# A change to a kernel

A Trainium2 kernel in Tile. Each change is traced through the code before it is run; then its result is given, and at the end why.

## The inputs

From the reference program:

~~~python
D_MODEL = 2048
BATCH = 1
SEQ = 512
DEPTH = 2
N_MIXERS = 2
NORM_EPS = 1e-6
ATT_HEADS = 16
ATT_HEAD_DIM = 128
ATT_WIDTH = ATT_HEADS * ATT_HEAD_DIM
IDX_HEADS = 16
IDX_HEAD_DIM = 64
TOPK_MAX = 256
Q_BLOCK = 128
A_IN = 4 * ATT_WIDTH + IDX_HEADS * IDX_HEAD_DIM + IDX_HEAD_DIM + IDX_HEADS
REL_BUCKETS = 32
REL_MAX_DIST = 128
SSM_EXPAND = 2
SSM_INNER = SSM_EXPAND * D_MODEL
SSM_HEAD_DIM = 64
SSM_HEADS = SSM_INNER // SSM_HEAD_DIM
SSM_GROUPS = 8
SSM_STATE = 128
SSM_CONV = 4
SSM_CHUNK = 128
SSM_CONV_CH = SSM_INNER + 2 * SSM_GROUPS * SSM_STATE
B_IN = SSM_INNER + SSM_CONV_CH + SSM_HEADS
N_A_LAYERS = (DEPTH + N_MIXERS - 1) // N_MIXERS
N_B_LAYERS = DEPTH // N_MIXERS
kernel_name = "hybrid_dsa_ssd_interleaved"
_drawn_inputs = setup_inputs
def setup_inputs(seed: int = 0) -> dict:
    key = jax.random.key(seed)
    ks = jax.random.split(key, 16)
    f32 = jnp.float32
    x = jax.random.normal(ks[0], (BATCH, SEQ, D_MODEL), f32)
    norm_w = 1.0 + 0.02 * jax.random.normal(ks[1], (DEPTH, D_MODEL), f32)
    a_w_in = jax.random.normal(ks[2], (N_A_LAYERS, D_MODEL, A_IN), f32) * D_MODEL ** -0.5
    a_w_out = jax.random.normal(ks[3], (N_A_LAYERS, ATT_WIDTH, D_MODEL), f32) * ATT_WIDTH ** -0.5
    rel_bias = 0.5 * jax.random.normal(ks[4], (REL_BUCKETS, ATT_HEADS), f32)
    b_w_in = jax.random.normal(ks[5], (N_B_LAYERS, D_MODEL, B_IN), f32) * D_MODEL ** -0.5
    b_conv_w = jax.random.normal(ks[6], (N_B_LAYERS, SSM_CONV, SSM_CONV_CH), f32) * SSM_CONV ** -0.5
    b_conv_b = 0.01 * jax.random.normal(ks[7], (N_B_LAYERS, SSM_CONV_CH), f32)
    dt0 = jnp.exp(jax.random.uniform(ks[8], (N_B_LAYERS, SSM_HEADS), f32,
                                     math.log(1e-3), math.log(1e-1)))
    b_dt_bias = dt0 + jnp.log(-jnp.expm1(-dt0))
    b_a_log = jnp.log(jax.random.uniform(ks[9], (N_B_LAYERS, SSM_HEADS), f32, 1.0, 16.0))
    b_d = 1.0 + 0.1 * jax.random.normal(ks[10], (N_B_LAYERS, SSM_HEADS), f32)
    b_norm_w = 1.0 + 0.02 * jax.random.normal(ks[11], (N_B_LAYERS, SSM_INNER), f32)
    b_w_out = jax.random.normal(ks[12], (N_B_LAYERS, SSM_INNER, D_MODEL), f32) * SSM_INNER ** -0.5
    final_norm_w = 1.0 + 0.02 * jax.random.normal(ks[13], (D_MODEL,), f32)
    return {"x": x, "norm_w": norm_w, "a_w_in": a_w_in, "a_w_out": a_w_out, "rel_bias": rel_bias,
            "b_w_in": b_w_in, "b_conv_w": b_conv_w, "b_conv_b": b_conv_b, "b_dt_bias": b_dt_bias,
            "b_a_log": b_a_log, "b_d": b_d, "b_norm_w": b_norm_w, "b_w_out": b_w_out,
            "final_norm_w": final_norm_w}
def setup_inputs(seed=0):
    import zlib
    import numpy as np
    out = dict(_drawn_inputs(seed))
    spreads = {}
    factors = {'b_conv_b': 5.589, 'b_norm_w': 4.043, 'final_norm_w': 2.774}
    for name, (base, spread) in spreads.items():
        noise = np.random.default_rng([zlib.crc32(name.encode()), seed]).standard_normal(out[name].shape)
        drawn = base * np.exp(spread * noise) if base else spread * noise
        out[name] = __import__('jax').numpy.asarray(drawn.astype(out[name].dtype))
    for name, factor in factors.items():
        out[name] = (out[name] * factor).astype(out[name].dtype)
    return out
~~~

## The kernel

This version passes the check below.

~~~python
import math
from collections import deque
from contextlib import ExitStack
import numpy as np
import concourse.bass as bass
import concourse.tile as tile
from concourse import mybir
from concourse._compat import with_exitstack
F32 = mybir.dt.float32
F32R = mybir.dt.float32r
AF = mybir.ActivationFunctionType
ALU = mybir.AluOpType
AX = mybir.AxisListType.X
P = 128
S = 512
D = 2048
KD = D // P
NB = S // P
HA = 16
HI = 64
TOPK = 128
EPS = 1e-6
INNER = 4096
KI = INNER // P
HB = 64
G = 8
STATE = 128
LEAD = 3
HOP = 2
NEG = -1e30
FILL = -1e37
GONE = -3e38
C_NW0, C_NW1, C_FW, C_BNW, C_CW, C_CB, C_D = 0, 16, 32, 48, 80, 272, 320
NCOLS = 352
@with_exitstack
def kernel_body(
    ctx: ExitStack,
    tc: tile.TileContext,
    xT: bass.AP,
    wa: bass.AP,
    wav: bass.AP,
    wai: bass.AP,
    wao: bass.AP,
    wb: bass.AP,
    wbd: bass.AP,
    wbo: bass.AP,
    cols_in: bass.AP,
    heads_in: bass.AP,
    rel_in: bass.AP,
    onehot_in: bass.AP,
    outT: bass.AP,
):
    nc = tc.nc
    ve, sc, te, gp, sy = nc.vector, nc.scalar, nc.tensor, nc.gpsimd, nc.sync
    const = ctx.enter_context(tc.tile_pool(name="const", bufs=1))
    raw_pool = ctx.enter_context(tc.tile_pool(name="raw", bufs=2))
    slots = ctx.enter_context(tc.tile_pool(name="slots", bufs=90))
    small = ctx.enter_context(tc.tile_pool(name="small", bufs=24))
    banks = ctx.enter_context(tc.tile_pool(name="banks", bufs=8, space=bass.MemoryType.PSUM))
    dram = ctx.enter_context(tc.tile_pool(name="dram", bufs=1, space=bass.MemoryType.DRAM))
    ctx.enter_context(tc.manual_schedule())
    def T(name, dt=F32):
        return slots.tile([P, S], dt, tag="u", name=name)
    def SM(name, n=4):
        return small.tile([P, 4], F32, tag="sm", name=name)[:, :n]
    def PS(name):
        return banks.tile([P, S], F32, tag="s", name=name)
    def f(ap):
        return ap.bitcast(F32)
    def mul(out, a, b):
        ve.tensor_tensor(out=out, in0=a, in1=b, op=ALU.mult)
    def add(out, a, b):
        ve.tensor_tensor(out=out, in0=a, in1=b, op=ALU.add)
    def sub(out, a, b):
        ve.tensor_tensor(out=out, in0=a, in1=b, op=ALU.subtract)
    def split(hi, lo, src):
        sc.copy(out=hi, in_=src)
        yield HOP
        sub(lo, src, f(hi))
    def split_scaled(name, src, col):
        hi, lo = T(name + "h", F32R), T(name + "l", F32R)
        sc.activation(out=hi, in_=src, func=AF.Copy, scale=col)
        yield HOP
        ve.scalar_tensor_tensor(out=lo, in0=src, scalar=col, in1=f(hi), op0=ALU.mult, op1=ALU.subtract)
        return hi, lo
    cols = const.tile([P, NCOLS], F32, name="cols")
    heads = const.tile([HB, 2], F32, name="heads")
    sy.dma_start(out=cols, in_=cols_in)
    ve.tensor_scalar(out=cols[:, C_CW:C_D], in0=cols[:, C_CW:C_D], scalar1=0.5, scalar2=None, op0=ALU.mult)
    def col(base, k):
        return cols[:, base + k : base + k + 1]
    ones = const.tile([P, P], F32, name="ones")
    ident = const.tile([P, P], F32, name="ident")
    tri = const.tile([P, P], F32, name="tri")
    cmax = const.tile([P, P], F32, name="cmax")
    m0 = const.tile([P, P], F32, name="m0")
    ve.memset(ones, 1.0)
    ve.memset(cmax, 3e38)
    ve.memset(m0, 0.0)
    gp.affine_select(out=ident, in_=ones, pattern=[[1, P]], compare_op=ALU.is_equal, fill=0.0,
                     base=0, channel_multiplier=-1)
    gp.affine_select(out=tri, in_=ones, pattern=[[1, P]], compare_op=ALU.is_ge, fill=0.0,
                     base=0, channel_multiplier=-1)
    gp.affine_select(out=cmax, in_=cmax, pattern=[[-1, P]], compare_op=ALU.is_ge, fill=FILL,
                     base=0, channel_multiplier=1)
    gp.affine_select(out=m0, in_=m0, pattern=[[-1, P]], compare_op=ALU.is_ge, fill=NEG,
                     base=0, channel_multiplier=1)
    rbc = const.tile([P, S], F32, name="rbc")
    rcol = const.tile([P, 4], F32, name="rcol")
    qscale = const.tile([P, 4], F32, name="qscale")
    iwc = const.tile([P, NB, HA], F32, name="iwc")
    dt_tok = const.tile([P, NB, HB], F32, name="dt_tok")
    naloc = const.tile([P, NB, HB], F32, name="naloc")
    dtd = const.tile([P, 2, HB], F32, name="dtd")
    negA = const.tile([HB, 1], F32, name="negA")
    threads = []
    now = [0]
    def spawn(gen, delay=1):
        threads.append([now[0] + delay, gen])
    def run(gen):
        if gen is not None:
            spawn(gen, 0)
            step_threads()
    def step_threads():
        for th in list(threads):
            while th[0] <= now[0]:
                try:
                    th[0] = now[0] + max(next(th[1]) or 1, 1)
                except StopIteration:
                    threads.remove(th)
                    break
    class Dense:
        def __init__(self, src, ncol, nk, operand, evac, t0=0, t1=S, packed=False, early=None,
                     order=None, keep=(), given=None):
            self.order = list(order or range(nk // 4))
            self.keep, self.given = keep, given
            self.src, self.ncol, self.nk, self.operand, self.evac = src, ncol, nk, operand, evac
            self.t0, self.t1, self.packed, self.early = t0, t1, packed, early
            self.raw = {}
            self.w = {}
        def load(self, c, eng=sy):
            r = raw_pool.tile([P, 16 * P], F32, tag="raw", name="raw")
            src = self.src if self.nk == 16 else self.src[c]
            eng.dma_start(out=r[:, : 16 * self.ncol], in_=src.rearrange("p k j -> p (k j)"))
            n = 4 * self.ncol
            for u in range(4):
                self.raw[4 * c + u] = r[:, u * n : (u + 1) * n]
        def load_unit(self, u, eng):
            r = T("rawu")
            eng.dma_start(out=r, in_=self.src[:, 4 * u : 4 * u + 4].rearrange("p k j -> p (k j)"))
            self.raw[u] = r
        def split_hi(self, u):
            n = 4 * self.ncol
            if self.given and u in self.given.keep:
                return
            if self.packed:
                w = T("wp", F32R).rearrange("p (k j) -> p k j", k=4)
                self.w[u] = [w[:, :, : self.ncol], w[:, :, self.ncol : 2 * self.ncol], w[:, :, : 2 * self.ncol]]
            else:
                self.w[u] = [T(nm, F32R)[:, :n].rearrange("p (k j) -> p k j", k=4) for nm in ("wh", "wl")]
            sc.copy(out=self.w[u][0], in_=self.raw[u].rearrange("p (k j) -> p k j", k=4))
        def split_lo(self, u):
            if self.given and u in self.given.keep:
                return
            hi, lo = self.w[u][:2]
            sub(lo, self.raw.pop(u).rearrange("p (k j) -> p k j", k=4), f(hi))
        def mm(self, u, kk):
            first = u == self.order[0] and kk == 0
            if first:
                self.acc = PS("acc")
            ts, m = slice(self.t0, self.t1), self.ncol
            out = self.acc[:, : self.t1 - self.t0]
            held = self.given.w if self.given and u in self.given.keep else self.w
            w = [a[:, kk] for a in held[u]]
            k = 4 * u + kk
            xh, xl = self.operand(k)
            last = u == self.order[-1] and kk == 3
            if self.packed:
                te.matmul(out[: 2 * m], w[2], xh[:, ts], start=first, stop=last, skip_group_check=True)
                te.matmul(out[:m], w[0], xl[:, ts], start=False, stop=last, skip_group_check=True)
            else:
                te.matmul(out[:m], w[0], xh[:, ts], start=first, stop=False)
                te.matmul(out[:m], w[0], xl[:, ts], start=False, stop=False)
                te.matmul(out[:m], w[1], xh[:, ts], start=False, stop=last)
            if kk == 3 and u not in self.keep:
                del held[u]
            if last:
                run(self.evac(out if self.packed else out[:m]))
    class TokenMajor:
        given, early = None, None
        def __init__(self, src, operand, evac):
            self.src, self.operand, self.evac, self.nk = src, operand, evac, 64
            self.raw, self.w = {}, {}
        def load(self, c, eng=sy):
            r = raw_pool.tile([P, 16 * P], F32, tag="raw", name="raw")
            eng.dma_start(out=r, in_=self.src[c].rearrange("p k j -> p (k j)"))
            for u in range(4):
                self.raw[4 * c + u] = r[:, u * S : (u + 1) * S]
        def split_hi(self, u):
            self.w[u] = [T("wh", F32R), T("wl", F32R)]
            sc.copy(out=self.w[u][0], in_=self.raw[u])
        def split_lo(self, u):
            sub(self.w[u][1], self.raw.pop(u), f(self.w[u][0]))
        def mm(self, u, b):
            if u == 0 and b == 0:
                self.acc = [PS("acc") for _ in range(NB)]
            wh, wl = self.w[u]
            xh, xl = self.operand(u)
            bs, out = slice(b * P, (b + 1) * P), self.acc[b]
            te.matmul(out, xh[:, bs], wh, start=u == 0, stop=False)
            te.matmul(out, xh[:, bs], wl, start=False, stop=False)
            te.matmul(out, xl[:, bs], wh, start=False, stop=u == 15)
            if b == NB - 1:
                del self.w[u]
            if u == 15:
                run(self.evac(out, b))
    tiles = []
    units = []
    hooks = {}
    def dense(src, ncol, nk, operand, evac, **kw):
        d = Dense(src, ncol, nk, operand, evac, **kw)
        tiles.append(d)
        if d.early is None:
            for u in d.order:
                units.append((d, u))
        return d
    def at_unit(idx, fn):
        hooks.setdefault(idx, []).append(fn)
    def rms_chain(acc, count, want_cols, done):
        ss = PS("ss")
        for b in range(NB):
            te.matmul(ss[:, b : b + 1], acc[:, b * P : (b + 1) * P], ones[:, 0:1], start=True, stop=True)
        r = yield from rsqrt_cols(ss[:, :4], count)
        yield 4
        bc = PS("bc")
        for b in range(NB):
            te.matmul(bc[:, b * P : (b + 1) * P], r[:, b : b + 1].to_broadcast([P, P]), ident,
                      start=True, stop=True)
        ve.tensor_copy(out=rbc, in_=bc)
        if want_cols:
            ve.tensor_copy(out=rcol, in_=r)
        if done:
            done()
    def rsqrt_cols(ss, count):
        n = ss.shape[1]
        v, r, t = SM("v", n), SM("r", n), SM("t", n)
        ve.tensor_scalar(out=v, in0=ss, scalar1=1.0 / count, scalar2=EPS, op0=ALU.mult, op1=ALU.add)
        sc.activation(out=t, in_=v, func=AF.Sqrt)
        yield HOP
        ve.reciprocal(out=r, in_=t)
        mul(t, v, r)
        mul(t, t, r)
        ve.tensor_scalar(out=t, in0=t, scalar1=-0.5, scalar2=1.5, op0=ALU.mult, op1=ALU.add)
        mul(r, r, t)
        return r
    class SquareSum:
        def __init__(self):
            self.acc = None
        def push(self, x):
            q = T("sq")
            sc.activation(out=q, in_=x, func=AF.Square)
            yield HOP
            if self.acc is None:
                self.acc = q
            else:
                add(self.acc, self.acc, q)
    xf, xhl = {}, {}
    def load_x(k, eng):
        xf[k] = T("x")
        eng.dma_start(out=xf[k], in_=xT[k])
    def prep_x(k):
        xhl[k] = yield from split_scaled("x", xf[k], col(C_NW0, k))
    opA = lambda k: xhl[k]
    sum0 = SquareSum()
    def square_x():
        for k in range(KD):
            yield from sum0.push(xf.pop(k))
            yield 1
        yield 4
        yield from rms_chain(sum0.acc, D, True, after_rms0)
    def after_rms0():
        ve.tensor_scalar(out=qscale, in0=rcol, scalar1=P ** -0.5, scalar2=None, op0=ALU.mult)
    bias_scr = dram.tile([HA, P * 385], F32, name="bias_scr")
    def bias_setup():
        rel, oh = T("rel"), T("oh")
        sy.dma_start(out=rel[:32, :HA], in_=rel_in)
        sy.dma_start(out=oh[:32, :384], in_=onehot_in)
        yield 16
        r = PS("r")
        te.matmul(r[:HA, :384], rel[:32, :HA], oh[:32, :384], start=True, stop=True)
        rs, c0 = T("rs"), SM("c0", 1)
        ve.tensor_copy(out=c0[:HA], in_=r[:HA, 0:1])
        ve.tensor_scalar(out=rs[:HA, :384], in0=r[:HA, :384], scalar1=c0[:HA], scalar2=None, op0=ALU.subtract)
        dst = bias_scr.rearrange("h (p m) -> h p m", m=385)[:, :, 0:384]
        sy.dma_start(out=dst, in_=rs[:HA, None, :384].to_broadcast([HA, P, 384]))
    def bias_load(h):
        b = T("bias")
        src = bias_scr[h : h + 1, 127 : 127 + P * 384]
        src = src.rearrange("o (p m) -> (o p) m", m=384)[:, 0:256]
        sy.dma_start(out=b[:, :256], in_=src)
        return b[:, :256]
    iqhl = {}
    ikhl = []
    score = {}
    sel = {}
    def evac_iq(t):
        def go(ps):
            a, b = T("iqa", F32R), T("iqb", F32R)
            for q, h, l in ((a, slice(0, HI), slice(HI, P)), (b, slice(HI, P), slice(0, HI))):
                sc.copy(out=q[h, :384], in_=ps[h])
                yield HOP
                sub(q[l, :384], ps[h], f(q[h, :384]))
            iqhl[t] = (a, b)
        return go
    def evac_idx(ps):
        ik, iw = T("ik"), T("iw")
        mul(ik[:HI], ps[:HI], rbc[:HI])
        mul(iw[HI : HI + HA], ps[HI : HI + HA], rbc[HI : HI + HA])
        hi, lo = T("ikh", F32R), T("ikl", F32R)
        yield 1
        yield from split(hi[:HI], lo[:HI], ik[:HI])
        sy.dma_start(out=f(hi[HI:]), in_=f(hi[:HI]))
        sy.dma_start(out=f(lo[HI:]), in_=f(lo[:HI]))
        ikhl.extend([hi, lo])
        spawn(index_thread(iw), 14)
    def index_thread(iw):
        pt = PS("iwt")
        for b in range(NB):
            te.transpose(pt[:, b * HA : (b + 1) * HA], iw[HI : HI + HA, b * P : (b + 1) * P],
                         ident[HI : HI + HA, HI : HI + HA])
        ve.tensor_tensor(out=iwc, in0=pt[:, : NB * HA].rearrange("p (b h) -> p b h", h=HA),
                         in1=rcol[:, :, None].to_broadcast([P, NB, HA]), op=ALU.mult)
        ve.tensor_scalar(out=iwc, in0=iwc, scalar1=(HA * HI) ** -0.5, scalar2=None, op0=ALU.mult)
        yield 1
        hi, lo = ikhl
        pend = None
        for i in range(1, NB):
            w = (i + 1) * P
            s = T("score")
            score[i] = s
            for h in range(HA):
                q = iqhl[h // 2][h % 2]
                r = slice((h % 2) * HI, (h % 2 + 1) * HI)
                qs = slice((i - 1) * P, i * P)
                ps = PS("dots")
                te.matmul(ps[:, :w], q[:, qs], hi[:, :w], start=True, stop=False)
                te.matmul(ps[:, :w], q[r, qs], lo[r, :w], start=False, stop=True)
                rl = T("relu")
                yield 1
                sc.activation(out=rl[:, :w], in_=ps[:, :w], func=AF.Relu)
                yield HOP
                if h == 0:
                    ve.tensor_scalar(out=s[:, :w], in0=rl[:, :w], scalar1=iwc[:, i, h : h + 1], scalar2=None,
                                     op0=ALU.mult)
                else:
                    ve.scalar_tensor_tensor(out=s[:, :w], in0=rl[:, :w], scalar=iwc[:, i, h : h + 1],
                                            in1=s[:, :w], op0=ALU.mult, op1=ALU.add)
            dg = s[:, i * P : w]
            ve.tensor_tensor(out=dg, in0=dg, in1=cmax, op=ALU.min)
            spawn(topk_thread(i, w))
        iqhl.clear()
        ikhl.clear()
    def topk_thread(i, w):
        s = score.pop(i)
        for r in range(TOPK // 8):
            m8 = small.tile([P, 8], F32, tag="m8", name="m8")
            ve.max(out=m8, in_=s[:, :w])
            ve.match_replace(out=s[:, :w], in_to_replace=m8, in_values=s[:, :w], imm_value=GONE)
            yield i + 1
        ve.tensor_scalar(out=s[:, :w], in0=s[:, :w], scalar1=-2e38, scalar2=NEG, op0=ALU.is_gt, op1=ALU.mult)
        sel[i] = s
    silu_g, o_wait, og, oghl = {}, {}, {}, {}
    qhl, khl, vhl, bias_t = {}, {}, {}, {}
    def silu_from(ps, out):
        zr, t = T("zr"), T("th")
        ve.scalar_tensor_tensor(out=zr, in0=ps, scalar=0.5, in1=rbc, op0=ALU.mult, op1=ALU.mult)
        yield 1
        sc.activation(out=t, in_=zr, func=AF.Tanh)
        yield HOP
        ve.scalar_tensor_tensor(out=out, in0=t, scalar=1.0, in1=zr, op0=ALU.add, op1=ALU.mult)
    def evac_g(h):
        def go(ps):
            s = T("silug")
            yield from silu_from(ps, s)
            if h in o_wait:
                o = o_wait.pop(h)
                mul(o, o, s)
                og[h] = o
            else:
                silu_g[h] = s
        return go
    def evac_q(h):
        def go(ps):
            hi, lo = T("qh", F32R), T("ql", F32R)
            bias_t[h] = bias_load(h)
            yield from split(hi, lo, ps)
            qhl[h] = (hi, lo)
        return go
    def evac_k(h):
        def go(ps):
            kf, hi, lo = T("kf"), T("kh", F32R), T("kl", F32R)
            mul(kf, ps, rbc)
            yield 1
            yield from split(hi, lo, kf)
            khl[h] = (hi, lo)
            spawn(head_thread(h), 3)
        return go
    def evac_v(grp):
        def go(ps, b):
            hi, lo = T("vh", F32R), T("vl", F32R)
            vhl[grp, b] = (hi, lo)
            sc.activation(out=hi, in_=ps, func=AF.Copy, scale=rcol[:, b : b + 1])
            yield HOP
            ve.scalar_tensor_tensor(out=lo, in0=ps, scalar=rcol[:, b : b + 1], in1=f(hi), op0=ALU.mult,
                                    op1=ALU.subtract)
        return go
    def head_thread(h):
        qh, ql = qhl.pop(h)
        kh, kl = khl.pop(h)
        bias = bias_t.pop(h)
        la, lb, lc = T("la"), T("lb"), T("lc")
        prob = {3: la, 0: lb[:, :P], 2: lb[:, P:], 1: lc[:, : 2 * P]}
        pb = None
        for grp in ((3,), (2, 0), (1,)):
            ps = PS("sps")
            for i in grp:
                w = (i + 1) * P
                o = ps[:, P:] if i == 2 else ps[:, :w]
                qs = slice(i * P, w)
                te.matmul(o, qh[:, qs], kh[:, :w], start=True, stop=False)
                te.matmul(o, qh[:, qs], kl[:, :w], start=False, stop=False)
                te.matmul(o, ql[:, qs], kh[:, :w], start=False, stop=True)
            yield 2
            for i in grp:
                w = (i + 1) * P
                o = ps[:, P:] if i == 2 else ps[:, :w]
                l = prob[i]
                nm, sm = SM("nm", 1), SM("sm", 1)
                ve.scalar_tensor_tensor(out=l[:, :w], in0=o, scalar=qscale[:, i : i + 1],
                                        in1=(sel[i][:, :w] if i else m0), op0=ALU.mult, op1=ALU.add)
                if i:
                    add(l[:, w - 2 * P : w], l[:, w - 2 * P : w], bias)
                else:
                    add(l[:, :P], l[:, :P], bias[:, P:])
                yield 1
                ve.tensor_reduce(out=nm, in_=l[:, :w], op=ALU.max, axis=AX, negate=True)
                yield 1
                sc.activation(out=l[:, :w], in_=l[:, :w], func=AF.Exp, bias=nm, accum_out=sm)
                yield HOP
                ve.reciprocal(out=sm, in_=sm)
                ve.tensor_scalar(out=l[:, :w], in0=l[:, :w], scalar1=sm, scalar2=None, op0=ALU.mult)
            yield 1
        yield 2
        pt = {}
        for grp in ((0,), (1, 3), (2,)):
            ps = PS("ptp")
            n = 0
            hi, lo = T("pth", F32R), T("ptl", F32R)
            for j in grp:
                for i in range(j, NB):
                    te.transpose(ps[:, n + (i - j) * P : n + (i - j + 1) * P],
                                 prob[i][:, j * P : (j + 1) * P], ident)
                w = (NB - j) * P
                pt[j] = (hi[:, n : n + w], lo[:, n : n + w])
                n += w
            yield 2
            yield from split(hi[:, :n], lo[:, :n], ps[:, :n])
            yield 1
        yield 3
        o = PS("av")
        for j in range(NB):
            hs = slice((h % 4) * P, (h % 4 + 1) * P)
            vh, vl = vhl[h // 4, j]
            ph, pl = pt[j]
            te.matmul(o[:, j * P :], vh[:, hs], ph, start=j == 0, stop=False, skip_group_check=True)
            te.matmul(o[:, j * P :], vh[:, hs], pl, start=False, stop=False, skip_group_check=True)
            te.matmul(o[:, j * P :], vl[:, hs], ph, start=False, stop=j == NB - 1, skip_group_check=True)
            if h % 4 == 3:
                del vhl[h // 4, j]
        res = T("og")
        yield 2
        if h in silu_g:
            mul(res, o, silu_g.pop(h))
            og[h] = res
        else:
            sc.copy(out=res, in_=o)
            o_wait[h] = res
    def og_convert_thread():
        for h in range(HA):
            while h not in og:
                yield 1
            x = og.pop(h)
            hi, lo = T("ogh", F32R), T("ogl", F32R)
            yield from split(hi, lo, x)
            oghl[h] = (hi, lo)
        sel.clear()
    x1_scr = dram.tile([KD, P, S], F32, name="x1_scr")
    xres, x1hl = {}, {}
    sum1 = SquareSum()
    def res_load(src, j):
        xres[j] = T("xres")
        sy.dma_start(out=xres[j], in_=src[j])
    def evac_oa(j):
        def go(ps):
            x1 = xres.pop(j)
            add(x1, x1, ps)
            sy.dma_start(out=x1_scr[j], in_=x1)
            if j + 2 < KD:
                res_load(xT, j + 2)
            if j < KD - 1:
                yield 1
            x1hl[j] = yield from split_scaled("x1", x1, col(C_NW1, j))
            yield from sum1.push(x1)
            if j == KD - 1:
                oghl.clear()
                spawn(rms_chain(sum1.acc, D, False, None), 8)
        return go
    r_scr = dram.tile([HB, 768], F32, name="r_scr")
    dt_ready = [False]
    def evac_dt(ps):
        H = slice(0, HB)
        v, v2 = T("dtv")[H], T("dtl")[H]
        sc.copy(out=v2, in_=ps[HB:])
        yield HOP
        add(v, v2, ps[H])
        mul(v, v, rbc[H])
        yield 2
        ve.tensor_scalar(out=v, in0=v, scalar1=heads[:, 0:1], scalar2=None, op0=ALU.add)
        a, u, z, w, pz = T("a")[H], T("uu")[H], T("z")[H], T("w")[H], T("pz")[H]
        yield 1
        sc.activation(out=a, in_=v, func=AF.Abs)
        yield 1
        sc.activation(out=u, in_=a, func=AF.Exp, scale=-1.0)
        yield HOP
        ve.tensor_scalar(out=z, in0=u, scalar1=2.0, scalar2=None, op0=ALU.add)
        for c in range(2 * NB):
            yield 2
            ve.reciprocal(out=w[:, c * 64 : (c + 1) * 64], in_=z[:, c * 64 : (c + 1) * 64])
        yield 2
        mul(z, u, w)
        mul(w, z, z)
        yield 2
        ve.tensor_scalar(out=pz, in0=w, scalar1=1.0 / 15, scalar2=1.0 / 13, op0=ALU.mult, op1=ALU.add)
        for c in (11, 9, 7, 5, 3, 1):
            mul(pz, pz, w)
            ve.tensor_scalar(out=pz, in0=pz, scalar1=1.0 / c, scalar2=None, op0=ALU.add)
            yield 3
        mul(pz, pz, z)
        ve.tensor_scalar(out=v, in0=v, scalar1=0.0, scalar2=None, op0=ALU.max)
        yield 3
        dt = T("dt")[H]
        ve.scalar_tensor_tensor(out=dt, in0=pz, scalar=2.0, in1=v, op0=ALU.mult, op1=ALU.add)
        sc.activation(out=negA, in_=heads[:, 1:2], func=AF.Exp)
        yield HOP
        ve.tensor_scalar(out=negA, in0=negA, scalar1=-1.0, scalar2=None, op0=ALU.mult)
        ad, one = a, u
        ve.tensor_scalar(out=ad, in0=dt, scalar1=negA, scalar2=None, op0=ALU.mult)
        ve.memset(one, 1.0)
        yield 3
        scans = []
        for c in range(NB):
            t = T("scan")[H]
            n = S - c * P
            ve.tensor_tensor_scan(out=t[:, :n], data0=one[:, :n], data1=ad[:, c * P :], initial=0.0,
                                  op0=ALU.mult, op1=ALU.add)
            scans.append(t)
            yield 2
        r0, r1, r2, r3 = scans
        for o, src in ((0, r0[:, : 2 * P]), (256, r2[:, : 2 * P]), (512, r1[:, :P]), (640, r3[:, :P])):
            sy.dma_start(out=r_scr[:, o : o + src.shape[1]], in_=src)
        yield 8
        pt = PS("dtp")
        for c in range(NB):
            te.transpose(pt[:, c * HB : (c + 1) * HB], dt[:, c * P : (c + 1) * P], ident[H, H])
            te.transpose(pt[:, 256 + c * HB : 256 + (c + 1) * HB], scans[c][:, :P], ident[H, H])
        yield 2
        ve.tensor_copy(out=dt_tok, in_=pt[:, :256].rearrange("p (c h) -> p c h", h=HB))
        ve.tensor_scalar(out=naloc, in0=pt[:, 256:].rearrange("p (c h) -> p c h", h=HB), scalar1=-1.0, scalar2=None,
                         op0=ALU.mult)
        end = PS("end")
        for c, last in ((0, 2 * P - 1), (1, P - 1)):
            te.matmul(end[:, c * HB : (c + 1) * HB], scans[c][:, last : last + 1].to_broadcast([HB, P]), ident[H, H],
                      start=True, stop=True)
        yield 2
        ve.tensor_tensor(out=dtd, in0=end[:, : 2 * HB].rearrange("p (c h) -> p c h", h=HB), in1=naloc[:, :2], op=ALU.add)
        yield 1
        sc.activation(out=dtd, in_=dtd, func=AF.Exp)
        yield HOP
        ve.tensor_tensor(out=dtd, in0=dtd, in1=dt_tok[:, :2], op=ALU.mult)
        dt_ready[0] = True
    opB = lambda k: x1hl[k]
    bhl, chl, cbt, state_in, xs, xdt, yoff, decay, bcl = {}, {}, {}, {}, {}, {}, {}, {}, {}
    zs, yy, yg, yghl = {}, {}, {}, {}
    def conv_silu(ps, ct, out):
        rw, hh = T("rw"), T("hh")
        mul(rw, ps, rbc)
        yield 1
        sc.activation(out=hh, in_=rw, func=AF.Identity, scale=col(C_CW, 4 * ct + 3), bias=col(C_CB, ct))
        yield HOP
        for d in (1, 2, 3):
            ve.scalar_tensor_tensor(out=hh[:, d:], in0=rw[:, : S - d], scalar=col(C_CW, 4 * ct + 3 - d),
                                    in1=hh[:, d:], op0=ALU.mult, op1=ALU.add)
            yield 1
        t = rw
        sc.activation(out=t, in_=hh, func=AF.Tanh)
        yield HOP
        ve.scalar_tensor_tensor(out=out, in0=t, scalar=1.0, in1=hh, op0=ALU.add, op1=ALU.mult)
    def evac_bc(g, which):
        def go(ps):
            v = T("bcv")
            yield from conv_silu(ps, (KI if which is bhl else KI + G) + g, v)
            hi, lo = T("bch", F32R), T("bcl", F32R)
            yield 1
            yield from split(hi, lo, v)
            which[g] = (hi, lo, v)
            if which is chl:
                spawn(cb_thread(g), 11)
        return go
    def cb_thread(g):
        bh, bl, bv = bhl.pop(g)
        ch, cl, _ = chl.pop(g)
        cba, cbb = T("cba"), T("cbb")
        pa, pb = PS("cpa"), PS("cpb")
        for s, pp in ((0, pa[:, :256]), (2, pa[:, 256:]), (1, pb[:, :P]), (3, pb[:, P:256])):
            ss = slice(s * P, (s + 1) * P)
            ls = slice(s * P, (s // 2 + 1) * 256)
            te.matmul(pp, bh[:, ss], ch[:, ls], start=True, stop=False)
            te.matmul(pp, bh[:, ss], cl[:, ls], start=False, stop=False)
            te.matmul(pp, bl[:, ss], ch[:, ls], start=False, stop=True)
            if s == 2:
                yield 1
        for s in range(2):
            te.transpose(pb[:, 256 + s * P : 256 + (s + 1) * P], bv[:, s * P : (s + 1) * P], ident)
        yield 2
        cut = lambda a: a.rearrange("p (e l) -> p e l", l=P)
        tri2 = tri[:, None, :].to_broadcast([P, 2, P])
        ve.tensor_tensor(out=cut(cba)[:, 0:4:2], in0=cut(pa)[:, 0:4:2], in1=tri2, op=ALU.mult)
        sc.copy(out=cut(cba)[:, 1:4:2], in_=cut(pa)[:, 1:4:2])
        yield 1
        ve.tensor_tensor(out=cut(cbb)[:, :2], in0=cut(pb)[:, :2], in1=tri2, op=ALU.mult)
        bth, btl = T("bth", F32R)[:, :256], T("btl", F32R)[:, :256]
        yield from split(bth, btl, pb[:, 256:])
        cbt[g] = [cba[:, :256], cba[:, 256:], cbb[:, :256]]
        state_in[g] = (bth, btl, ch, cl)
    def evac_x(p):
        def go(ps):
            v = T("xs")
            yield from conv_silu(ps, p, v)
            xs[p] = v
        return go
    def evac_z(p):
        def go(ps):
            v = T("zs")
            yield from silu_from(ps, v)
            zs[p] = v
            yield from try_yg(p)
        return go
    yg_scr = dram.tile([KI, P, S], F32, name="yg_scr")
    sum2 = SquareSum()
    SPILL = 24
    def try_yg(p):
        if p in zs and p in yy:
            y = yy.pop(p)
            mul(y, y, zs.pop(p))
            if p < SPILL:
                sy.dma_start(out=yg_scr[p], in_=y)
                yg[p] = None
            else:
                yg[p] = y
            yield 1
            yield from sum2.push(y)
    def bc_load(p):
        ts = []
        for m in range(3):
            t = T("bc")
            src = r_scr[2 * p : 2 * p + 2, 256 * m : 256 * (m + 1)]
            sy.dma_start(out=t.rearrange("p (e l) -> p e l", e=2), in_=src[None].to_broadcast([P, 2, 256]))
            ts.append(t)
        bcl[p] = ts
    heads2 = lambda a: a.rearrange("p (c e d) -> p c e d", e=2, d=64)
    def xdt_make(p, d2):
        ps = PS("xst")
        for c in range(NB):
            te.transpose(ps[:, c * P : (c + 1) * P], xs[p][:, c * P : (c + 1) * P], ident)
        v, hi, lo = T("xdt"), T("xdh", F32R), T("xdl", F32R)
        hs = slice(2 * p, 2 * p + 2)
        yield 2
        ve.tensor_tensor(out=heads2(v), in0=heads2(ps), in1=dt_tok[:, :, hs, None].to_broadcast([P, NB, 2, 64]),
                         op=ALU.mult)
        ve.tensor_tensor(out=heads2(d2), in0=heads2(ps[:, :256]),
                         in1=dtd[:, :, hs, None].to_broadcast([P, 2, 2, 64]), op=ALU.mult)
        yield 1
        yield from split(hi, lo, v)
        xdt[p] = (hi, lo)
    def pairs_thread(p):
        bth, btl, ch, cl = state_in[p // 4]
        d2 = T("xd2")
        for e in range(2):
            yield from xdt_make(p + e, d2[:, 256 * e : 256 * e + 256])
        hi, lo = T("xd2h", F32R), T("xd2l", F32R)
        yield from split(hi, lo, d2)
        yield 8
        st = PS("st")[:, :256]
        blk = lambda a, s: a.rearrange("p (e c d) -> p c e d", e=2, c=2)[:, s]
        for s in range(2):
            ss = slice(s * P, (s + 1) * P)
            te.matmul(st, bth[:, ss], blk(hi, s), start=s == 0, stop=False)
            te.matmul(st, bth[:, ss], blk(lo, s), start=False, stop=False)
            te.matmul(st, btl[:, ss], blk(hi, s), start=False, stop=s == 1)
        sh, sl = T("sth", F32R)[:, :256], T("stl", F32R)[:, :256]
        yield 2
        yield from split(sh, sl, st)
        yield 5
        yo = PS("yo")
        for e in range(2):
            o, es = yo[:, 256 * e : 256 * e + 256], slice(e * P, (e + 1) * P)
            te.matmul(o, sh[:, es], ch[:, 256:], start=True, stop=False)
            te.matmul(o, sh[:, es], cl[:, 256:], start=False, stop=False)
            te.matmul(o, sl[:, es], ch[:, 256:], start=False, stop=True)
        t = T("yo")
        yield 2
        sc.copy(out=t, in_=yo)
        for e in range(2):
            yoff[p + e] = t[:, 256 * e : 256 * e + 256]
    BLOCK = (0, 2, None)
    def m_make(p, m):
        t = bcl[p][m]
        t3 = t.rearrange("p (e l) -> p e l", e=2)
        cb = cbt[p // 4][m]
        if m == 1:
            ex = T("ex")[:, :256]
            for e in range(2):
                r = slice(64 * e, 64 * e + 64)
                sc.activation(out=ex[r], in_=t3[r, e], func=AF.Exp)
            decay[p] = ex
            yield 1
        for e in range(2):
            parts = ((0, 256, BLOCK[m]),) if m < 2 else ((0, P, 1), (P, 256, 3))
            for a, b, s in parts:
                ve.tensor_scalar(out=t3[:, e, a:b], in0=t3[:, e, a:b], scalar1=naloc[:, s, 2 * p + e : 2 * p + e + 1],
                                 scalar2=0.0, op0=ALU.add, op1=ALU.min)
        yield 1
        sc.activation(out=t, in_=t, func=AF.Exp)
        yield HOP
        ve.tensor_tensor(out=t3, in0=t3, in1=cb[:, None, :].to_broadcast([P, 2, 256]), op=ALU.mult)
        hi, lo = T("mh", F32R), T("ml", F32R)
        yield 1
        yield from split(hi, lo, t)
        yield 8
        while m_next[0] != (p, m):
            yield 1
        yield from m_mul(p, m, hi, lo)
    yps = {}
    m_next = [(0, 0)]
    def m_mul(p, m, hi, lo):
        m_next[0] = (p, m + 1) if m < 2 else (p + 1, 0)
        if m == 0:
            yps[p] = (PS("yx"), PS("yl"))
        yx, yl = yps[p]
        xh, xl = xdt[p]
        two = lambda a: a.rearrange("p (e l) -> p e l", e=2)
        if m < 2:
            todo = [(BLOCK[m], yl if m else yx, hi, lo, True, False)]
        else:
            todo = [(1, two(yx)[:, :, P:], two(hi)[:, :, :P], two(lo)[:, :, :P], False, True),
                    (3, two(yl)[:, :, P:], two(hi)[:, :, P:], two(lo)[:, :, P:], False, True)]
        for s, out, mh, ml, first, last in todo:
            ss = slice(s * P, (s + 1) * P)
            te.matmul(out, xh[:, ss], mh, start=first, stop=False, skip_group_check=True)
            te.matmul(out, xh[:, ss], ml, start=False, stop=False, skip_group_check=True)
            te.matmul(out, xl[:, ss], mh, start=False, stop=last, skip_group_check=True)
        if m == 2:
            v = T("yy")
            while p not in yoff:
                yield 1
            yield 2
            x = xs.pop(p)
            del yps[p]
            late = slice(256, 512)
            mul(v[:, late], yoff.pop(p), decay.pop(p))
            ve.scalar_tensor_tensor(out=v[:, late], in0=x[:, late], scalar=col(C_D, p), in1=v[:, late],
                                    op0=ALU.mult, op1=ALU.add)
            yield 1
            for e in range(2):
                r, es = slice(64 * e, 64 * e + 64), slice(256 * e, 256 * e + 256)
                ve.scalar_tensor_tensor(out=v[r, :256], in0=x[r, :256], scalar=col(C_D, p)[r], in1=yx[r, es],
                                        op0=ALU.mult, op1=ALU.add)
                add(v[r, late], v[r, late], yl[r, es])
                yield 1
            yy[p] = v
            xdt.pop(p)
            bcl.pop(p)
            yield from try_yg(p)
    PACE = 11
    def ssd_thread():
        while not dt_ready[0]:
            yield 1
        bc_load(0)
        due = 0
        for p in range(KI):
            if p % 2 == 0 and p not in started:
                while p + 1 not in xs or p // 4 not in state_in:
                    yield 1
                started.add(p)
                spawn(pairs_thread(p), 0)
            if p + 1 < KI:
                bc_load(p + 1)
            while p not in xdt:
                yield 1
            for m in range(3):
                while now[0] < due:
                    yield 1
                due = now[0] + PACE
                spawn(m_make(p, m), 0)
                if p % 2 == 1 and m == 0 and p + 2 in xs and p + 1 < KI and (p + 1) // 4 in state_in:
                    started.add(p + 1)
                    spawn(pairs_thread(p + 1), 0)
            if p % 4 == 3 and p // 4 > 0:
                cbt.pop(p // 4 - 1)
                state_in.pop(p // 4 - 1)
    started = set()
    opO = lambda k: yghl[k]
    ygr = {}
    def yg_reload(p):
        if yg[p] is None:
            ygr[p] = T("ygr")
            sy.dma_start(out=ygr[p], in_=yg_scr[p])
        else:
            ygr[p] = yg[p]
    def yg_convert(p):
        yghl[p] = yield from split_scaled("yg", ygr.pop(p), col(C_BNW, p))
    x2 = {}
    sum3 = SquareSum()
    def residual_ob(t, ps, j, ts):
        mul(t, ps, rbc[:, ts])
        add(t, t, xres[j][:, ts])
    def evac_ob(j):
        def go(ps):
            t = PS("x2p") if j >= KD - 5 else T("x2")
            residual_ob(t, ps, j, slice(0, S))
            del xres[j]
            if j + 2 < KD:
                res_load(x1_scr, j + 2)
            yield 1
            yield from sum3.push(t)
            sc.activation(out=t, in_=t, func=AF.Copy, scale=col(C_FW, j))
            x2[j] = t
        return go
    def evac_last(half):
        def go(ps):
            j = KD - 1
            ts = slice(256 * half, 256 * half + 256)
            if half == 0:
                x2[j] = T("x2")
            t = x2[j][:, ts]
            residual_ob(t, ps, j, ts)
            q = T("sq")[:, :256]
            sc.activation(out=q, in_=t, func=AF.Square)
            sc.activation(out=t, in_=t, func=AF.Copy, scale=col(C_FW, j))
            yield HOP if half else 6
            ss = PS("ss")
            for b in range(2):
                c = slice(ts.start + b * P, ts.start + (b + 1) * P)
                te.matmul(ss[:, b : b + 1], sum3.acc[:, c], ones[:, 0:1], start=True, stop=False)
                te.matmul(ss[:, b : b + 1], q[:, b * P : (b + 1) * P], ones[:, 0:1], start=False, stop=True)
            r = yield from rsqrt_cols(ss[:, :2], D)
            yield 1 if half else 6
            bc = PS("bc")
            for b in range(2):
                te.matmul(bc[:, b * P : (b + 1) * P], r[:, b : b + 1].to_broadcast([P, P]), ident,
                          start=True, stop=True)
            rf = T("rf")[:, :256]
            sc.copy(out=rf, in_=bc[:, :256])
            yield 1
            for j in range(0, KD, 2):
                o = T("out")
                for e in range(2):
                    mul(o[:, 256 * e : 256 * e + 256], x2[j + e][:, ts], rf)
                sy.dma_start(out=outT[j : j + 2, :, ts].rearrange("j p l -> p j l"),
                             in_=o.rearrange("p (j l) -> p j l", j=2))
                yield 2
        return go
    U = []
    def mark():
        return len(units)
    EARLY_TILES = 5
    for t in range(8):
        dense(wa[t], P, 16, opA, evac_iq(t), t0=P, early=t if t < EARLY_TILES else None)
        if t == EARLY_TILES - 1:
            for u in range(4):
                for d in tiles:
                    units.append((d, u))
    dense(wai, 80, 16, opA, evac_idx)
    for h in range(12):
        dense(wa[8 + h], P, 16, opA, evac_g(h))
    for h in range(HA):
        if h % 4 == 0:
            d = TokenMajor(wav[h // 4], opA, evac_v(h // 4))
            tiles.append(d)
            for u in range(16):
                units.append((d, u))
        dense(wa[24 + 2 * h], P, 16, opA, evac_q(h))
        dense(wa[25 + 2 * h], P, 16, opA, evac_k(h))
    u_fill_a = mark()
    for h in range(12, HA):
        dense(wa[8 + h], P, 16, opA, evac_g(h))
    u_out_a = mark()
    for j in range(KD):
        dense(wao[j], P, 16, lambda k: oghl[k], evac_oa(j))
    u_b = mark()
    dense(wbd, HB, 16, opB, evac_dt, packed=True)
    zi = 0
    for g in range(G):
        dense(wb[KI + KI + g], P, 16, opB, evac_bc(g, bhl))
        dense(wb[KI + KI + G + g], P, 16, opB, evac_bc(g, chl))
        for q in range(4):
            dense(wb[KI + 4 * g + q], P, 16, opB, evac_x(4 * g + q))
        for _ in range(3):
            dense(wb[zi], P, 16, opB, evac_z(zi))
            zi += 1
    u_fill_b = mark()
    while zi < KI:
        dense(wb[zi], P, 16, opB, evac_z(zi))
        zi += 1
    u_out_b = mark()
    for j in range(KD - 1):
        dense(wbo[j], P, 32, opO, evac_ob(j))
    first_half = dense(wbo[KD - 1], P, 32, opO, evac_last(0), t1=256, keep=(4, 5, 6, 7))
    dense(wbo[KD - 1], P, 32, opO, evac_last(1), t0=256, order=range(7, -1, -1), given=first_half)
    u_end = mark()
    at_unit(40, lambda: spawn(bias_setup(), 0))
    at_unit(17, lambda: spawn(square_x(), 0))
    at_unit(u_fill_a, lambda: spawn(og_convert_thread(), 0))
    at_unit(u_out_a - 2, lambda: [res_load(xT, j) for j in range(2)])
    at_unit(u_b - 4, lambda: sy.dma_start(out=heads, in_=heads_in))
    at_unit(u_b, lambda: spawn(ssd_thread(), 1))
    EARLY = 18
    def convert_thread():
        for p in range(3):
            yg_reload(p)
        nxt = 3
        yield 1
        for p in range(KI):
            while p >= EARLY and now[0] < 4 * (u_out_b - 3):
                yield 1
            while p not in yg:
                yield 1
            while nxt < KI and nxt in yg and nxt <= p + 3:
                yg_reload(nxt)
                nxt += 1
            spawn(yg_convert(p), 0)
            if p < EARLY:
                yield 4
            else:
                yield 1
    at_unit(u_out_b - 24, lambda: spawn(convert_thread(), 0))
    at_unit(u_out_b + 5, lambda: spawn(rms_chain(sum2.acc, INNER, False, x1hl.clear), 0))
    at_unit(u_out_b + 1, lambda: [res_load(x1_scr, j) for j in range(2)])
    chunks = [(d, c) for d in tiles if d.early is None for c in range(1 if d.given else d.nk // 16)]
    nxt_chunk = [0]
    def load_next(eng=sy):
        if nxt_chunk[0] < len(chunks):
            d, c = chunks[nxt_chunk[0]]
            d.load(c, eng)
            nxt_chunk[0] += 1
    early = tiles[:EARLY_TILES]
    def load_early(u, eng):
        early[0].load_unit(u, eng)
        for k in range(4 * u, 4 * u + 4):
            load_x(k, eng)
            yield 1
        for d in early[1:]:
            d.load_unit(u, eng)
            yield 1
    def load_early_thread():
        for u in range(1, 4):
            yield from load_early(u, sc)
            yield 3
        load_next(sc)
        yield 8
        load_next(sc)
    for _ in load_early(0, sy):
        pass
    def prep_x_thread():
        for k in range(4, KD):
            spawn(prep_x(k), 0)
            yield 3
    def split_now(i):
        d, u = units[i]
        d.split_hi(u)
        d.split_lo(u)
    split_now(0)
    for k in range(4):
        for _ in prep_x(k):
            pass
    for i in range(1, LEAD):
        split_now(i)
    spawn(load_early_thread(), 0)
    spawn(prep_x_thread(), 3)
    for i in range(u_end):
        j = i + LEAD
        for kk in range(4):
            now[0] = 4 * i + kk
            if j < u_end and kk == 0:
                units[j][0].split_hi(units[j][1])
            if j < u_end and kk == 2:
                units[j][0].split_lo(units[j][1])
                if units[j][1] % 4 == 3 and units[j][0].early is None and not units[j][0].given:
                    load_next()
            if kk == 0:
                for fn in hooks.get(i, []):
                    fn()
            step_threads()
            units[i][0].mm(units[i][1], kk)
    now[0] += 1
    while threads:
        step_threads()
        now[0] += 1
def _rel_onehot():
    n = np.maximum(255 - np.arange(384), 0)
    nf = np.maximum(n, 1).astype(np.float32)
    large = 16 + (np.log(nf / np.float32(16)) / np.float32(math.log(8.0)) * np.float32(16)).astype(np.int32)
    bucket = np.where(n < 16, n, np.minimum(large, 31))
    return (bucket[None, :] == np.arange(32)[:, None]).astype(np.float32)
def _tiled(w):
    k, n = w.shape
    return np.ascontiguousarray(w.reshape(k // P, P, n // P, P).transpose(2, 1, 0, 3))
def _cols(v):
    return np.ascontiguousarray(v.reshape(-1, P).T)
def kernel(**inputs):
    import numpy as _np
    import concourse.bacc as _bacc
    import concourse.tile as _tile
    from concourse import mybir as _mybir
    from concourse.bass_utils import run_bass_kernel_spmd as _run
    v = {k: _np.asarray(a) for k, a in inputs.items()}
    a = v["a_w_in"][0]
    w = HA * P
    qk = _np.stack([a[:, i * w : (i + 1) * w].reshape(D, HA, P) for i in range(2)], axis=2)
    main = _np.concatenate([a[:, 4 * w : 4 * w + 1024], a[:, 3 * w : 4 * w], qk.reshape(D, 2 * w)], axis=1)
    wv = a[:, 2 * w : 3 * w].reshape(4, 4, P, 4, S)
    idx = a[:, 4 * w + 1024 :]
    b = v["b_w_in"][0]
    nb = INNER + INNER + 2 * G * STATE
    conv_w = v["b_conv_w"][0].reshape(4, 48, P).transpose(2, 1, 0).reshape(P, 192)
    dexp = _np.repeat(v["b_d"][0], 64)
    arrays = {
        "xT": _np.ascontiguousarray(v["x"][0].T).reshape(KD, P, S),
        "wa": _tiled(main),
        "wav": _np.ascontiguousarray(wv.transpose(3, 0, 2, 1, 4)),
        "wai": _np.ascontiguousarray(idx.reshape(KD, P, 80).transpose(1, 0, 2)),
        "wao": _tiled(v["a_w_out"][0]),
        "wb": _tiled(b[:, :nb]),
        "wbd": _np.ascontiguousarray(b[:, nb:].reshape(KD, P, HB).transpose(1, 0, 2)),
        "wbo": _np.ascontiguousarray(
            v["b_w_out"][0].reshape(2, KD, P, KD, P).transpose(3, 0, 2, 1, 4)),
        "cols": _np.ascontiguousarray(_np.concatenate(
            [_cols(v["norm_w"][0]), _cols(v["norm_w"][1]), _cols(v["final_norm_w"]), _cols(v["b_norm_w"][0]),
             conv_w, _cols(v["b_conv_b"][0]), _cols(dexp)], axis=1)),
        "heads": _np.ascontiguousarray(_np.stack([v["b_dt_bias"][0], v["b_a_log"][0]], axis=1)),
        "rel": _np.ascontiguousarray(v["rel_bias"]),
        "onehot": _rel_onehot(),
    }
    nc = _bacc.Bacc("TRN2", target_bir_lowering=False, num_devices=1)
    args = [nc.dram_tensor(n, x.shape, _mybir.dt.from_np(x.dtype), kind="ExternalInput").ap()
            for n, x in arrays.items()]
    args.append(nc.dram_tensor("out_0_dram", (KD, P, S), F32, kind="ExternalOutput").ap())
    with _tile.TileContext(nc) as tc:
        kernel_body(tc, *args)
    r = _run(nc, [arrays], core_ids=[0])
    out = r.results[0]["out_0_dram"].reshape(D, S)
    return _np.ascontiguousarray(out.T).reshape(1, S, D)
~~~

## The check

Each version is built for the chip and then run in the instruction-level simulator with its race detector on. The run must end, and the outputs must be finite and agree with the reference within bounds. A version can fail by a data race, a semaphore race, a deadlock, NaN or inf, wrong values, a read of memory that it has not written, or a refusal by the build. The simulator fills memory that was never written with NaN and refuses most reads of bytes that still belong to an earlier tile. Tile gives a tile its slot at its first write; tiles of one tag take their slots in the order in which the code first writes them, while other ready work may be reordered; a deadlock over slots is found when the kernel is built.

## Change 1, to the kernel above

~~~diff
--- before.py
+++ after.py
@@ -54,7 +54,7 @@
     ve, sc, te, gp, sy = nc.vector, nc.scalar, nc.tensor, nc.gpsimd, nc.sync
     const = ctx.enter_context(tc.tile_pool(name="const", bufs=1))
     raw_pool = ctx.enter_context(tc.tile_pool(name="raw", bufs=2))
-    slots = ctx.enter_context(tc.tile_pool(name="slots", bufs=90))
+    slots = ctx.enter_context(tc.tile_pool(name="slots", bufs=78))
     small = ctx.enter_context(tc.tile_pool(name="small", bufs=24))
     banks = ctx.enter_context(tc.tile_pool(name="banks", bufs=8, space=bass.MemoryType.PSUM))
     dram = ctx.enter_context(tc.tile_pool(name="dram", bufs=1, space=bass.MemoryType.DRAM))
~~~

### Trace

1. The diff has one hunk. `slots = ... tile_pool(name="slots", bufs=90)` becomes `bufs=78`. It touches only pool `slots`, tag "u", tile shape [P, S] F32 (2048 bytes per partition). No PSUM bank, DRAM tile, semaphore line, shape or index changes. `small`, `banks`, `raw_pool` and `const` keep their counts.

2. Space: the tag shrinks from 90 x 2 KiB = 180 KiB to 78 x 2 KiB = 156 KiB per partition. The pool falls by 24 KiB, so no space refusal can come from it.

3. Data hazards: does a smaller ring reuse a slot too early? A slot is handed over only after all accessors of the old tile, and the needed waits are generated. Reuse therefore delays work and does not corrupt it. The question left is whether more than 78 tiles must ever be live together.

4. Early phase, attention input. `xhl` holds 16 pairs = 32 tiles until the last q/k/g projection. Added to these are `iqhl` (8 x 2 = 16), weights in flight (early tiles are split only `LEAD` = 3 units ahead, about 8 tiles), raw units `T("rawu")`, and the `xf` tiles. An exact peak here is long to form and is not needed if a later phase decides.

5. Output phase of layer B: which tiles must stay? `yg_convert` fills `yghl[p]` through `split_scaled`, giving one hi and one lo tile for each p in 0..31. That is 64 tiles. `opO` reads k = 4u + kk for u = 0..7, so each of the 16 `wbo` columns reads all 32 pairs. The last column, `Dense(wbo[KD - 1], ..., t0=256, order=range(7, -1, -1), given=first_half)`, reads every pair again. No pair can be released before that final pass.

6. On top of these, `evac_ob(j)` keeps `x2[j]`. The line is `t = PS("x2p") if j >= KD - 5 else T("x2")`, and KD - 5 = 11, so j = 0..10 take SBUF slots: 11 tiles. They are read by `mul(o[...], x2[j + e][:, ts], rf)` inside `evac_last`, which follows the whole first half of column 15. `sum3.acc` is one more tile, read in `evac_last` for both halves.

7. First trips: at the end of column 0 the fixed set is 64 + 1 + 1 = 66. Beside it are two `xres` tiles and weight pairs for about 4 units (8 tiles), making 76, so the first column still fits, with a `sq` tile to spare. Middle trip: after column 5 the fixed set is 64 + 6 + 1 = 71, plus 8 weights and an `xres` or two, which is 80 or more with the written lead.

8. Could the lead merely stall rather than deadlock? A weight split waiting for a slot could be freed by an earlier matmul if those matmuls precede it. Taking the count without that lead settles it. In column 15, `keep=(4, 5, 6, 7)` stops `del held[u]`, and those 4 units x 2 = 8 weight tiles are read again by the second half. When the first half reaches u = 7, the tiles that must coexist include 64 (`yghl`) + 11 (`x2`) + 1 (`sum3.acc`) + 8 (kept weights) = 84. Every one has a later reader: the second half's matmuls, the output `mul`, or the second half's `ss` matmul.

9. Cross-check against the passing count: 84 plus `xres[15]`, `T("x2")` for j = 15 and a `sq` makes 87. At column 10 the sum is 64 + 11 + 1 + 8 weights + 2 `xres` + 1 `sq` = 87. Both fit in 90 and neither in 78.

10. Does anything free a slot out of order? `x1hl.clear` and `oghl.clear` concern other tiles, which are already gone from the sums. `ygr` tiles are finished by then. Under `manual_schedule()` the code's order of first writes stands, and tiles of one tag are first written in that order anyway. A weight tile asking for the 79th slot waits for a `yghl` or `x2` release, and that release waits for matmuls needing the weight tile.

11. Weighing: the cycle is certain on every schedule, since 84 mandatory tiles exceed 78 slots. An earlier phase could only meet the same kind of shortage sooner. No wrong value or race can come first, because the slot cycle is found while the kernel is built. The forecast is a deadlock over slots of tag "u".

Verdict before the run: it deadlocks (chance of passing: 2 in 100).

### Result

The version deadlocked.

~~~text
DeadlockException: Deadlock detected!
Tile raw_7267 (needed by I-7268, InstDMACopy from kernel.py::144) is waiting for a slot of tag 'raw' (without tag= or offset=, a tile's tag is its name) of pool 'raw' (bufs=2); all of that tag's slots are held by raw_6997, raw_7116.
Tile ptl_7193 (needed by I-7230, InstTensorTensor from kernel.py::75) is waiting for a slot of tag 'u' of pool 'slots' (bufs=78); all of that tag's slots are held by bias_6981, kh_7091, kl_7092, la_7148, og_4788, og_4982, og_5548, og_5784, og_6016, og_6210, og_6776, og_7012, ogh_7105, ogh_7121, ogh_7135, ogh_7160, ogh_7178, ogh_7197, ogh_7213, ogl_7106, ogl_7122, ogl_7136, ogl_7161, ogl_7179, ogl_7198, pth_7142, pth_7192, ptl_7143, qh_6979, ql_6980, score_1069, score_1393, vh_6256, vh_6262, vh_6270, vh_6277, vl_6257, vl_6263, vl_6271, vl_6278, wh_7130, wh_7174, wh_7208, wl_7131, wl_7175, wl_72 [cut]
If the tiles on a line above must be live at the same time, raise bufs= for their tag or give some of them another tag.
  line 1068, in kernel: with _tile.TileContext(nc) as tc:
~~~

## Why change 1 failed

Another version passed the same check. Against the failing version:

~~~diff
--- before.py
+++ after.py
@@ -53,8 +53,8 @@
     nc = tc.nc
     ve, sc, te, gp, sy = nc.vector, nc.scalar, nc.tensor, nc.gpsimd, nc.sync
     const = ctx.enter_context(tc.tile_pool(name="const", bufs=1))
-    raw_pool = ctx.enter_context(tc.tile_pool(name="raw", bufs=2))
-    slots = ctx.enter_context(tc.tile_pool(name="slots", bufs=78))
+    raw_pool = ctx.enter_context(tc.tile_pool(name="raw", bufs=3))
+    slots = ctx.enter_context(tc.tile_pool(name="slots", bufs=86))
     small = ctx.enter_context(tc.tile_pool(name="small", bufs=24))
     banks = ctx.enter_context(tc.tile_pool(name="banks", bufs=8, space=bass.MemoryType.PSUM))
     dram = ctx.enter_context(tc.tile_pool(name="dram", bufs=1, space=bass.MemoryType.DRAM))
@@ -979,6 +979,8 @@
         load_next(sc)
         yield 8
         load_next(sc)
+        yield 16
+        load_next(sc)
     for _ in load_early(0, sy):
         pass
     def prep_x_thread():
~~~

Change 1 cuts tag `"u"` to `bufs=78`. The build stops at the end of attention, where `ptl_7193`, the low half in `hi, lo = T("pth", F32R), T("ptl", F32R)`, finds no slot.

The printed holders number 46, counting the truncated third `wl`:
- 8 `og`, 7 `ogh`, 6 `ogl`
- 8 `vh`/`vl`
- 5 of `qh`, `ql`, `kh`, `kl`, `bias`
- 1 `la`
- 3 `pth`/`ptl`
- 2 `score`
- 6 weights

The cut part must hold the other 32, likely the 16 pairs of `xhl`, which the remaining `evac_g` projections read. The likely state is heads 0 to 5 converted, 6 half converted, 7 to 11 waiting in `og`, 12 and 13 in `o_wait`, 14 splitting its probabilities, and 15 already in its softmax, since `la_7148` has a slot and was created after head 14's `pth_7142`. `og_convert_thread` turns one `og` into two tiles kept for the output projection, while `xhl` is still needed.

The blocked `sub` is on the vector queue. `raw_7267` waits behind two raw tiles that `split_lo` must read on that queue, so the raw wait is likely a consequence.

`bufs=86` removes the shortage by adding eight slots, a cure. The same diff also raises `raw` to `bufs=3` and adds a load, but the kernel before the change passed with `raw` at 2, so the raw ring alone was not the fault. The passing 90 had twelve more than 78. The rule comes from the message: all slots of the tag are held.

On a chip. The build stops while the instructions are being ordered, so no program exists and nothing reaches a chip.

The trace in hindsight. It reached the outcome by a later site than the reported one. Steps 5 to 8 decided it. Their 64 + 11 + 1 + 8 = 84 tiles recounts correctly and exceeds 78, but the build stopped earlier, so that site was not run at 78. Step 4 set aside the attention peak ("not needed if a later phase decides") and never counted the overlap of `og_convert_thread` with the last heads and `xhl`. Step 11 only allowed that an earlier phase might fail sooner. No counted number is false. The pass at 86 shows that step 9's 87 at column 10 need not all be live together.

To carry over. When a change lowers `bufs` of a shared tag, count the live tiles at each phase overlap, here `og_convert_thread` doubling `og` tiles while `xhl` and the last heads are live, and not only at the final phase.
